# A change to a kernel

A Trainium2 kernel in Tile. Each change is traced through the code before it is run; then its result is given, and at the end why.

## The inputs

From the reference program:

~~~python
D_MODEL = 1024
BATCH = 1
SEQ = 256
DEPTH = 2
GRID_W = 64
CTX_LEN = 256
NORM_EPS = 1e-6
N_MOD = 6
RET_HEADS = 4
RET_DK = 128
RET_DV = 256
RET_QK = RET_HEADS * RET_DK
RET_V = RET_HEADS * RET_DV
RET_CHUNK = 128
ROPE_BASE = 10000.0
CONV_W = 512
CONV_K = 3
POOL_WINDOWS = (2, 4, 8, 16)
POOL_GROUPS = 4
POOL_GDIM = 128
POOL_W = POOL_GROUPS * POOL_GDIM
N_BRANCH = 3
IN_SPLITS = (RET_QK, RET_QK, RET_V, RET_V, CONV_W, CONV_W, CONV_W, POOL_W, N_BRANCH * D_MODEL)
IN_WIDTH = 2 * RET_QK + 2 * RET_V + 3 * CONV_W + POOL_W + N_BRANCH * D_MODEL
N_GROUPS = 4
EXP_PER_GROUP = 4
N_EXPERTS = N_GROUPS * EXP_PER_GROUP
TOP_K_INNER = 2
D_FF_EXPERT = 512
kernel_name = 'hybrid_retention_conv_pool_hmoe_dit'
_drawn_inputs = setup_inputs
def setup_inputs(seed: int = 0) -> dict:
    key = jax.random.key(seed)
    ks = jax.random.split(key, 26)
    f32 = jnp.float32
    def nrm(k, shape, scale):
        return jax.random.normal(k, shape, f32) * scale
    D = D_MODEL
    decay_base = jnp.log(2.0 ** jnp.arange(5, 5 + RET_HEADS, dtype=f32) - 1.0)
    return {
        'x': nrm(ks[0], (BATCH, SEQ, D), 1.0),
        'c': nrm(ks[1], (BATCH, D), 1.0),
        'ctx': nrm(ks[2], (BATCH, CTX_LEN, D), 1.0),
        'c_ctx': nrm(ks[3], (D,), 1.0),
        'w_ada': nrm(ks[4], (DEPTH, D, N_MOD * D), 0.5 * D ** -0.5),
        'b_ada': nrm(ks[5], (DEPTH, N_MOD * D), 0.02),
        'norm1': 1.0 + nrm(ks[6], (DEPTH, D), 0.05),
        'norm2': 1.0 + nrm(ks[7], (DEPTH, D), 0.05),
        'w_in': nrm(ks[8], (DEPTH, D, IN_WIDTH), D ** -0.5),
        'ret_decay': decay_base[None, None, :] + nrm(ks[9], (DEPTH, 2, RET_HEADS), 0.1),
        'conv_w': nrm(ks[10], (DEPTH, CONV_K, CONV_W), CONV_K ** -0.5),
        'pool_w': nrm(ks[11], (DEPTH, POOL_GROUPS, POOL_GDIM, POOL_GDIM), POOL_GDIM ** -0.5),
        'pool_scale': 1.0 + nrm(ks[12], (DEPTH, POOL_W), 0.1),
        'w_ret_out': nrm(ks[13], (DEPTH, RET_V, D), RET_V ** -0.5),
        'w_conv_out': nrm(ks[14], (DEPTH, CONV_W, D), CONV_W ** -0.5),
        'w_pool_out': nrm(ks[15], (DEPTH, POOL_W, D), POOL_W ** -0.5),
        'w_o': nrm(ks[16], (DEPTH, D, D), D ** -0.5),
        'w_rg': nrm(ks[17], (DEPTH, D, N_GROUPS), D ** -0.5),
        'b_rg': nrm(ks[18], (DEPTH, N_GROUPS), 0.01),
        'w_re': nrm(ks[19], (DEPTH, D, N_EXPERTS), D ** -0.5),
        'b_re': nrm(ks[20], (DEPTH, N_EXPERTS), 0.01),
        'w1': nrm(ks[21], (DEPTH, N_EXPERTS, D, D_FF_EXPERT), D ** -0.5),
        'w3': nrm(ks[22], (DEPTH, N_EXPERTS, D, D_FF_EXPERT), D ** -0.5),
        'w2': nrm(ks[23], (DEPTH, N_EXPERTS, D_FF_EXPERT, D), D_FF_EXPERT ** -0.5),
        'final_norm': 1.0 + nrm(ks[24], (D,), 0.05),
    }
def setup_inputs(seed=0):
    import zlib
    import numpy as np
    out = dict(_drawn_inputs(seed))
    spreads = {}
    factors = {'b_rg': 7.793, 'b_re': 23.523}
    for name, (base, spread) in spreads.items():
        noise = np.random.default_rng([zlib.crc32(name.encode()), seed]).standard_normal(out[name].shape)
        drawn = base * np.exp(spread * noise) if base else spread * noise
        out[name] = jnp.asarray(drawn.astype(out[name].dtype))
    for name, factor in factors.items():
        out[name] = (out[name] * factor).astype(out[name].dtype)
    return out
~~~

## The kernel

This version passes the check below. Parts that the changes do not touch are left out, as marked.

~~~python
import numpy as np
import concourse.bass as bass
import concourse.tile as tile
from concourse import mybir
F32 = mybir.dt.float32
F32R = mybir.dt.float32r
BF = mybir.dt.bfloat16
F16 = mybir.dt.float16
I32 = mybir.dt.int32
AF = mybir.ActivationFunctionType
OP = mybir.AluOpType
AX = mybir.AxisListType
PSUM = bass.MemoryType.PSUM
DRAM = bass.MemoryType.DRAM
P = 128
D = 1024
KD = D // P
S = 256
NL = 2
H = 4
FF = 512
NE = 16
EPS = 1e-6
RSCALE = float(np.float32(128.0) ** np.float32(-0.5))
WIN = (2, 4, 8, 16)
PIECES = 88
NOVF = (7, 7)
GROUPS = ((2,) * 8, (2,) * 4)
YB = (4, 2)
PRE = (2,2)
POP = (3, 3)
GTB = 5
RATE = (0.6,0.4)
RAW, SPL = 4, 4
RAWX = (10,10)
AHEAD = 1
RUN = 2
BUB = (range(22, 24), range(0))
TR = (range(20,24),range(0))
MIX = (range(8, 22), range(8, 20))
NOWSPLIT = ((), (0, 2), (0, 2), (0, 2))
V_BADA, V_N1, V_N2, V_PS, V_CW, V_BR, V_WR = 0, 96, 112, 128, 132, 144, 164
V_W = 324
C_ID, C_DC, C_FN, C_EX, C_OV, C_CV, C_SL, C_A = 0, 128, 144, 152, 168, 172, 188, 190
C_SW, C_IO, C_RC, C_RS, C_IC, C_W = 190, 318, 830, 1086, 1342, 1406
def split_tile(nc, pool, shape, src, tag, bufs):
    hi = pool.tile(shape, F32R, name=tag + "h", tag=tag + "h", bufs=bufs)
    lo = pool.tile(shape, F32R, name=tag + "l", tag=tag + "l", bufs=bufs)
    nc.scalar.copy(hi, src)
    nc.vector.tensor_sub(lo, src, hi.bitcast(F32))
    return hi, lo
def trunk(tc, io):
    nc = tc.nc
    es = []
    def pool(name, bufs=1, **kw):
        cm = tc.tile_pool(name=name, bufs=bufs, **kw)
        return cm, cm.__enter__()
    def close(cm):
        cm.__exit__(None, None, None)
    cm_c, cst = pool("const", side="right")
    cm_w, ring = pool("ring", side="right")
    cm_p, ps = pool("ps", space=PSUM)
    cm_d, dram = pool("scratch", space=DRAM)
    def mm_ps(shape, dt=F32):
        return ps.tile(shape, dt, name="mm", tag="mm", bufs=4)
    def st_ps(shape, dt=F32):
        return ps.tile(shape, dt, name="st", tag="st", bufs=2)
    def y_ps(shape, dt=F32):
        return ps.tile(shape, dt, name="yy", tag="yy", bufs=2)
    con = cst.tile([P, C_W], F32, name="con")
    vec = cst.tile([P, NL, V_W], F32, name="vec")
    pw = cst.tile([P, NL, 4, P], F32, name="pw")
    nc.sync.dma_start(con[:, :C_A], io["con"][:, :C_A])
    cv = con[:, C_CV:C_CV + 16].rearrange("p (k v) -> p k v", v=2)
    tri = cst.tile([P, 2, P], BF, name="tri")
    ident = con[:, C_ID:C_ID + P]
    swap = con[:, C_SW:C_SW + P]
    iota = con[:, C_IO:C_IO + P]
    iotan = con[:, C_IO:C_IO + 2 * S]
    ropec = con[:, C_RC:C_RC + S]
    ropes = con[:, C_RS:C_RS + S]
    invc = con[:, C_IC:C_IC + 64].rearrange("p (g c) -> p g c", g=4)
    tokid = cst.tile([P, 4], F32, name="tokid")
    def late_consts():
        nc.sync.dma_start(con[:, C_A:], io["con"][:, C_A:])
        nc.sync.dma_start(pw, io["pw"])
        nc.gpsimd.iota(tokid, pattern=[[P, 4]], base=0, channel_multiplier=1,
                       allow_small_or_imprecise_dtypes=True)
        nc.vector.tensor_scalar(tri[:, 0], iota, tokid[:, 0:1], None, op0=OP.is_gt)
        nc.vector.memset(tri[:, 1], 1.0)
    ones = cst.tile([P, 1], F32, name="ones")
    nc.vector.memset(ones, 1.0)
    neghalf = cst.tile([P, 4], F32, name="neghalf")
    nc.vector.memset(neghalf, -0.5)
    mods = [cst.tile([P, 6 * KD, 2], F32, name=f"mod{l}") for l in range(NL)]
    sc_a = [[cst.tile([P, KD, 2], F32, name=f"sca{l}{i}") for i in range(2)] for l in range(NL)]
    sv = cst.tile([P, KD, 2], F32, name="sv")
    se = cst.tile([P, KD, 2], F32, name="se")
    nc.scalar.activation(se, cv, AF.Exp, scale=-1.0)
    nc.vector.tensor_scalar(se, se, 1.0, None, op0=OP.add)
    nc.vector.reciprocal(se, se)
    nc.vector.tensor_mul(sv, cv, se)
    svr = cst.tile([P, KD, 4], F32R, name="svr")
    nc.vector.tensor_copy(svr[:, :, 0:2], sv)
    nc.vector.tensor_sub(svr[:, :, 2:4], sv, svr[:, :, 0:2].bitcast(F32))
    more = []
    turns = [0]
    def load(src):
        t = None
        if more:
            xp, n = more[-1]
            if turns[0] % (RAW + n) < n:
                t = xp.tile([P, D], F32, name="rawx", tag="rawx", bufs=n)
            turns[0] += 1
        if t is None:
            t = ring.tile([P, D], F32, name="raw", tag="raw", bufs=RAW)
        nc.sync.dma_start(t, src)
        return t
    ahead = []
    def wsplit(src):
        return split_tile(nc, ring, [P, D], ahead.pop(0) if ahead else load(src), "w", SPL)
    def mm3(out, st, mv, start, stop):
        nc.tensor.matmul(out, st[0], mv[0], start=start, stop=False)
        nc.tensor.matmul(out, st[0], mv[1], start=False, stop=False)
        nc.tensor.matmul(out, st[1], mv[0], start=False, stop=stop)
    def ada_now(g, tmp):
        n4 = 4 if NOWSPLIT[g] else 2
        p_ = mm_ps([n4, 512])
        for i in range(4):
            src = io["wada0"][g, i]
            if i in NOWSPLIT[g]:
                ops = [(svr, 4, a) for a in wsplit(src)]
            else:
                ops = [(sv, 2, load(src))]
            for k in range(2):
                kk = 2 * i + k
                for st, m, w in ops:
                    nc.tensor.matmul(p_[0:m], st[:, kk], w[:, k * 512:k * 512 + 512], start=kk == 0 and w is ops[0][2],
                                     stop=kk == KD - 1 and w is ops[-1][2], skip_group_check=True)
        r = tmp.tile([4, 512], F32, name="arow", tag="arow", bufs=2)
        nc.scalar.copy(r[0:n4], p_)
        q = st_ps([P, 4, 2])
        for c in range(4):
            nc.tensor.matmul(q[:, c], r[0:n4, c * P:(c + 1) * P], con[0:n4, C_SL:C_SL + 2], start=True, stop=True)
        n = 4 * g
        nc.vector.tensor_add(mods[0][:, n:n + 4], q, vec[:, 0, V_BADA + 2 * n:V_BADA + 2 * n + 8].rearrange(
            "p (c v) -> p c v", v=2))
    part = {}
    dones = []
    def ada(l, i):
        g, hf = divmod(i, 2)
        w = load(io["wada"][l * 48 - 16 + i]).rearrange("p (k n) -> p k n", k=4)
        if hf == 0:
            part[l] = [cst.tile([P, 256], F32, name=f"acc{v}", tag=f"acc{v}", bufs=2) for v in range(2)]
        acc = part[l]
        for v in range(2):
            for k in range(4):
                s = sv[:, 4 * hf + k, v:v + 1]
                if hf == 0 and k == 0:
                    nc.vector.tensor_scalar(acc[v], w[:, k], s, None, op0=OP.mult)
                else:
                    nc.vector.scalar_tensor_tensor(acc[v], w[:, k], s, acc[v], op0=OP.mult, op1=OP.add)
        if hf == 1:
            def done():
                q = st_ps([P, 2, 2])
                for c in range(2):
                    for v in range(2):
                        nc.tensor.matmul(q[:, c, v:v + 1], acc[v][:, c * P:(c + 1) * P], ones,
                                         start=True, stop=True)
                n = 2 * g
                nc.vector.tensor_add(mods[l][:, n:n + 2], q,
                                     vec[:, l, V_BADA + 2 * n:V_BADA + 2 * n + 4].rearrange(
                                         "p (c v) -> p c v", v=2))
            dones.append(done)
    def ada_pe(l, g, tmp):
        w = [load(io["wada"][l * 48 - 16 + 2 * g + hf]).rearrange("p (k n) -> p k n", k=4) for hf in range(2)]
        def go():
            p_ = mm_ps([2, 256])
            for k in range(KD):
                nc.tensor.matmul(p_, sv[:, k], w[k // 4][:, k % 4], start=k == 0, stop=k == KD - 1)
            r = tmp.tile([2, 256], F32, name="prow", tag="prow", bufs=2)
            nc.scalar.copy(r, p_)
            q = st_ps([P, 2, 2])
            for c in range(2):
                nc.tensor.transpose(q[:, c], r[:, c * P:(c + 1) * P], ident[0:2, 0:2])
            n = 2 * g
            nc.vector.tensor_add(mods[l][:, n:n + 2], q, vec[:, l, V_BADA + 2 * n:V_BADA + 2 * n + 4].rearrange(
                "p (c v) -> p c v", v=2))
        return go
    def ada_scale(l, i):
        v0 = (V_N1, V_N2)[i]
        nc.vector.scalar_tensor_tensor(
            sc_a[l][i], mods[l][:, (3 * i + 1) * KD:(3 * i + 2) * KD], 1.0,
            vec[:, l, v0:v0 + 16].rearrange("p (k v) -> p k v", v=2), op0=OP.add, op1=OP.mult)
    queue = []
    credit = [0.0]
    def fill(n):
        while dones:
            dones.pop(0)()
        credit[0] += n
        while credit[0] >= 1.0:
            credit[0] -= 1.0
            if queue:
                queue.pop(0)()
    def fill_all():
        while queue or dones:
            fill(1)
    def q_ada(l, groups):
        for g in groups:
            for i in range(2):
                queue.append(lambda i=2 * g + i: ada(l, i))
            if g in (7, 19):
                queue.append(lambda i=g // 12: (fill(0), ada_scale(l, i)))
    ND = 2 * S - 1
    dg = dram.tile([NL * H, 2, ND], F32, name="dg")
    dw = dram.tile([NL * H, 2, P * ND], F32, name="dw")
    def decays(tp):
        q = NL * H
        rd = con[0:q, C_DC:C_DC + 2]
        t0 = tp.tile([q, 2], F32, name="t0")
        t1 = tp.tile([q, 2], F32, name="t1")
        lg = tp.tile([q, 2], F32, name="lg")
        nc.vector.tensor_scalar(t0, rd, -1.0, None, op0=OP.mult)
        nc.vector.tensor_tensor(t0, t0, rd, op=OP.min)
        nc.scalar.activation(t1, t0, AF.Exp)
        nc.scalar.activation(t1, t1, AF.Ln, bias=1.0)
        nc.vector.tensor_scalar(t0, rd, 0.0, None, op0=OP.min)
        nc.vector.tensor_sub(lg, t0, t1)
        dl = tp.tile([q, 3, ND], F32, name="dl")
        nc.gpsimd.iota(dl[:, 0], pattern=[[1, ND]], base=1 - S, channel_multiplier=0,
                       allow_small_or_imprecise_dtypes=True)
        nc.gpsimd.tensor_scalar(dl[:, 1], dl[:, 0], 0.0, None, op0=OP.is_ge)
        nc.gpsimd.tensor_scalar(dl[:, 2], dl[:, 0], 0.0, None, op0=OP.is_le)
        ev = [tp.tile([q, 2, ND], F32, name=f"ev{i}") for i in range(2)]
        for i, sg in enumerate((1.0, -1.0)):
            nc.gpsimd.tensor_scalar(ev[i][:, 0], dl[:, 0], sg, 0.0, op0=OP.mult, op1=OP.max)
            nc.gpsimd.tensor_scalar(ev[i][:, 1], dl[:, 0], sg, float(S), op0=OP.mult, op1=OP.add)
            nc.scalar.activation(ev[i], ev[i], AF.Exp, scale=lg[:, i:i + 1])
            nc.gpsimd.tensor_tensor(ev[i][:, 0], ev[i][:, 0], dl[:, 1 + i], op=OP.mult)
        nc.gpsimd.tensor_tensor(ev[0], ev[0], ev[1], op=OP.add)
        nc.gpsimd.tensor_scalar(ev[0], ev[0], RSCALE, 0.0, op0=OP.mult, op1=OP.add)
        nc.gpsimd.dma_start(dg, ev[0])
    def spread(l, h):
        i = l * H + h
        with tc.issue_after(normed[0].ins):
            nc.scalar.dma_start(dw[i].rearrange("m (p j) -> p m j", j=ND),
                                dg[i].unsqueeze(0).to_broadcast([P, 2, ND]))
    def table(tab, l, h):
        src = dw[l * H + h, :, P - 1:P - 1 + P * (ND - 1)].rearrange("m (p j) -> p m j", j=ND - 1)
        nc.scalar.dma_start(tab, src[:, :, 0:3 * P])
    class Rms:
        def __init__(self, tmp, n):
            self.tmp, self.n, self.nt = tmp, n, n // P
            self.acc = tmp.tile([P, n], F32, name="sqa", tag="sqa", bufs=1)
        def add(self, k, x):
            if k == 0:
                nc.scalar.activation(self.acc, x, AF.Square)
                return
            sq = self.tmp.tile([P, self.n], F32, name="sq", tag="sq", bufs=2)
            nc.scalar.activation(sq, x, AF.Square)
            nc.vector.tensor_add(self.acc, self.acc, sq)
        def total(self):
            p_ = y_ps([P, 4])
            for t in range(self.nt):
                nc.tensor.matmul(p_[:, t:t + 1], self.acc[:, t * P:(t + 1) * P], ones, start=True, stop=True)
            return p_
        def column(self):
            tmp, nt = self.tmp, self.nt
            p_ = self.total()
            ms = tmp.tile([P, 4], F32, name="ms", tag="ms", bufs=1)
            nc.vector.tensor_scalar(ms[:, :nt], p_[:, :nt], 1.0 / D, EPS, op0=OP.mult, op1=OP.add)
            r = tmp.tile([P, 4], F32, name="rs", tag="rs", bufs=1)
            nc.gpsimd.tensor_tensor(r[:, :nt], ms[:, :nt], neghalf[:, :nt], op=OP.pow)
            return r
        def finish(self):
            r = self.column()
            b = st_ps([P, self.n])
            for t in range(self.nt):
                nc.tensor.transpose(b[:, t * P:(t + 1) * P], r[:, t:t + 1].to_broadcast([P, P]), ident)
            return b
    class RmsP(Rms):
        def __init__(self, tmp, work, n):
            self.tmp, self.work, self.n, self.nt = tmp, work, n, n // P
            self.acc = tmp.tile([P, 4], F32, name="sqc", tag="sqc", bufs=1)
        def add(self, k, x):
# ... lines 286 to 288 left out
            sq = self.work.tile([P, self.n], F32, name="sq", tag="sq", bufs=3)
# ... lines 290 to 294 left out
            def sums(s=self.s, k=k):
                for t in range(self.nt):
                    nc.tensor.matmul(self.p[:, t:t + 1], s[:, t * P:(t + 1) * P], ones, start=k < RUN and t == 0,
                                     stop=k == KD - 1 and t == self.nt - 1, skip_group_check=True)
# ... lines 299 to 303 left out
        def total(self):
            return self.acc
    def rstd(tmp, x, n):
        r = Rms(tmp, n)
        for k in range(KD):
            r.add(k, x[:, k])
        return r.finish()
    normed = [None]
    def mix_norm(l, tmp, hT, x, b):
        for s, n in ((0, 2),) if l < NL - 1 else ((1, 1), (0, 1)):
            for k in range(KD):
                c = slice(s * S, (s + n) * S)
                h = tmp.tile([P, n * S], F32, name="hf", tag="hf", bufs=4)
# ... lines 317 to 328 left out
    def mixers(l, xsrc, x):
        last = l == NL - 1
        N = S if last else 2 * S
# ... lines 332 to 336 left out
        def nextw(k=KD):
            while len(ready) <= AHEAD:
                i = next(piece, None)
                if i is None:
                    break
                ready.append(wsplit(io["wmix"][l, i]))
            h, lo = ready.pop(0)
            return (h.rearrange("p (k n) -> p k n", k=k), lo.rearrange("p (k n) -> p k n", k=k))
        def proj(w, act, k0, nk, lo, n, ko=0):
            p_ = mm_ps([P, n])
            for k in range(nk):
                mm3(p_, (w[0][:, k0 + k], w[1][:, k0 + k]),
                    (act[0][:, ko + k, lo:lo + n], act[1][:, ko + k, lo:lo + n]), k == 0, k == nk - 1)
            return p_
        cm_a, mixa = pool(f"mixa{l}")
        hT = [mixa.tile([P, KD, 2 * S], F32R, name=f"hT{i}") for i in range(2)]
# ... lines 353 to 356 left out
        yr = [mixb.tile([P, KD, N], F32R, name=f"yr{i}") for i in range(2)]
        yc = [mixb.tile([P, 4, N], F32R, name=f"yc{i}") for i in range(2)]
        yp = [mixb.tile([P, 4, N], F32R, name=f"yp{i}") for i in range(2)]
# ... lines 360 to 362 left out
        def unit(f, *a):
            r = f(*a)
            pos[0] += 1
            for g in side.pop(pos[0], []):
                g()
            fill(RATE[l])
            return r
        def after(d, f):
            side.setdefault(pos[0] + 1 + d, []).append(f)
        def u_qk(h, i, qk):
            lo, n = (off, N) if i == 0 else (0, 2 * S)
            p_ = proj(nextw(), hT, 0, KD, lo, n)
            o = hd.tile([P, n], F32, name="qk", tag=f"qk{i}", bufs=1)
            raw = hd.tile([P, S], F32, name="qr", tag="qr", bufs=2)
# ... lines 377 to 380 left out
            def rope():
                sw = st_ps([P, S])
                nc.tensor.matmul(sw, swap, raw, start=True, stop=True)
                t = hd.tile([P, S], F32, name="rt", tag="rt", bufs=2)
                nc.vector.tensor_mul(t, raw, ropec)
                nc.vector.tensor_mul(o[:, n - S:], sw, ropes)
                nc.vector.tensor_add(o[:, n - S:], o[:, n - S:], t)
            after(1, rope)
        def u_v(t2, wv, v):
            p_ = mm_ps([P, 2, 2 * P])
            for t in range(2):
                for k in range(KD):
                    c = slice((2 * t2 + t) * P, (2 * t2 + t + 1) * P)
                    mm3(p_[:, t], (hT[0][:, k, c], hT[1][:, k, c]),
                        (wv[k // 4][0][:, k % 4], wv[k // 4][1][:, k % 4]), k == 0, k == KD - 1)
            nc.scalar.copy(v[:, 2 * t2:2 * t2 + 2], p_)
        def u_g(e, sg):
            p_ = proj(nextw(), hT, 0, KD, off, N)
            s = hd.tile([P, N], F32, name="sg", tag=f"sg{e}", bufs=2 if last else 1)
            nc.scalar.activation(s, p_, AF.Sigmoid)
            nc.vector.tensor_mul(s, s, p_)
            sg.append(s)
        def scores(tab, qk, pr):
            q, k_ = qk
            for j in range(4):
# ... lines 406 to 408 left out
                a = hd.tile([P, n], F32, name="pr", tag=f"pr{j}", bufs=1)
# ... lines 410 to 416 left out
        def attend(h, pr, v, sg):
            yn = hd.tile([P, nt, 2 * P], F32, name="yn", tag="yn", bufs=1)
            st = hd.tile([P, nt, 6], F32, name="bs", tag="bs", bufs=2)
            mv = hd.tile([P, nt, 2], F32, name="mv", tag="mv", bufs=2)
# ... lines 421 to 433 left out
            ve = hd.tile([P, 2, nt], F32, name="ve", tag="ve", bufs=2)
# ... lines 435 to 439 left out
            def turn():
                for e in range(2):
                    p_ = st_ps([P, N])
                    for t in range(nt):
                        nc.tensor.transpose(p_[:, t * P:(t + 1) * P], yn[:, t, e * P:(e + 1) * P], ident)
                    f = hd.tile([P, N], F32, name="yf", tag="f", bufs=2)
                    nc.vector.tensor_mul(f, p_, sg[e])
                    c = 2 * h + e
                    nc.scalar.copy(yr[0][:, c], f)
                    nc.vector.tensor_sub(yr[1][:, c], f, yr[0][:, c].bitcast(F32))
            after(2, turn)
        for h in range(H):
            tab = hd.tile([P, 2, 384], F32, name="tab", tag="tab", bufs=1)
# ... lines 453 to 465 left out
            v = hd.tile([P, 4, 2 * P], F32, name="v", tag="v", bufs=1)
# ... lines 467 to 478 left out
        def u_conv(j, i, c):
            p_ = proj(nextw(), hT, 0, KD, off, N)
            if i == 0:
                cs = hd.tile([P, nst, S], F32, name="cs", tag="cs", bufs=1)
                nc.scalar.copy(cs.rearrange("p a c -> p (a c)"), p_)
                c.append(cs)
            elif i == 1:
                u = hd.tile([P, nst, S + 2], F32, name="u", tag="u", bufs=1)
# ... lines 487 to 494 left out
            else:
                f = hd.tile([P, N], F32, name="f", tag="f", bufs=2)
# ... lines 497 to 499 left out
        def u_pool(j):
            win = WIN[j]
            W = S + 16
            pu = proj(nextw(), hT, 0, KD, off, N)
            b = [hd.tile([P, nst, W], F32, name=f"b{i}", tag=f"b{i}", bufs=1) for i in range(3 if win > 2 else 2)]
# ... lines 505 to 515 left out
            f = hd.tile([P, nst, S], F32, name="pf", tag="f", bufs=2)
# ... lines 517 to 521 left out
            def mix():
                p_ = st_ps([P, N])
                nc.tensor.matmul(p_, pw[:, l, j],
                                 f.rearrange("p a c -> p (a c)"), start=True, stop=True)
                sc = vec[:, l, V_PS + j:V_PS + j + 1]
                nc.scalar.activation(yp[0][:, j], p_, AF.Copy, scale=sc)
                nc.vector.scalar_tensor_tensor(yp[1][:, j], p_, sc, yp[0][:, j].bitcast(F32),
                                               op0=OP.mult, op1=OP.subtract)
# ... lines 530 to 541 left out
        mT = [mp.tile([P, KD, N], F32R, name=f"mT{i}") for i in range(2)]
        cm_h, gp = pool(f"gate{l}")
        for n in range(KD):
            acc = None
            for br in range(3):
                p_ = proj(nextw(), hT, 0, KD, off, N)
                s = gp.tile([P, N], F32, name="sig", tag=f"sig{br}", bufs=1)
                nc.scalar.activation(s, p_, AF.Sigmoid)
                fill(RATE[l])
                if br == 0:
                    o_ = proj(nextw(), yr, 0, KD, 0, N)
# ... lines 553 to 557 left out
                if br == 1:
                    fill(RATE[l])
                nc.vector.tensor_mul(s, s, o_)
                if acc is not None:
# ... lines 562 to 568 left out
        if x is None:
# ... lines 570 to 572 left out
            x["t"] = xp.tile([P, KD, 2 * S], F32, name="xT")
# ... lines 574 to 581 left out
        aw = tmp.tile([P, nst, KD, 20], F32, name="aw")
        brow = tmp.tile([P, nst, D], F32, name="brow")
        lb = tmp.tile([P, nst, 20], F32, name="lb")
# ... lines 585 to 601 left out
        xs = tmp.tile([P, nt, D], F32, name="xs")
        def chunk(n):
# ... lines 604 to 609 left out
            xa = tmp.tile([P, N], F32, name="xa", tag="xa", bufs=2)
# ... lines 611 to 622 left out
        for n in range(KD):
            p_ = proj(nextw(), mT, 0, KD, 0, N)
            more.append((rx, RAWX[l]))
            while len(early) < min(RAWX[l], PRE[l] * (n + 1)):
                early.append(load(io["wmoe"][(l,) + order[len(early)]]))
            more.pop()
# ... lines 629 to 637 left out
        x["ada"] = [ada_pe(l, g, mo) for g in BUB[l]]
        more.append((rx, RAWX[l]))
        ahead.extend(early)
        x.update(rms=rms, lp=lp, lb=lb, xs=xs, brow=brow)
# ... lines 642 to 644 left out
    def members(l, u):
        return [u, u + NE // 2] if l == NL - 1 else [u]
    def experts(l):
        return [e for u in range(NE // len(members(l, 0))) for e in members(l, u)]
    def moe(l, xd):
        xt = xd["t"]
        last = l == NL - 1
        N = S if last else 2 * S
# ... lines 653 to 655 left out
        NM = len(members(l, 0))
        NU = NE // NM
        x = xt[:, :, off:]
        mo, tmp, gx = xd["mo"], xd["tmp"], xd["gx"]
        h2d = dram.tile([N, D], F32, name=f"h2d{l}")
        exc = [mo.tile([P, nt, NE], F32, name=f"exc{j}") for j in range(2)]
        tw = [mo.tile([P, nt, 3], F32, name=f"tw{j}") for j in range(2)]
        rj = [mo.tile([P, nt], F32, name=f"rj{j}") for j in range(2)]
        cnt = mo.tile([P, NE], F32, name="cnt")
        slot = mo.tile([P, 3, NU], F32, name="slot")
        idx = mo.tile([P, NU], I32, name="idx")
        wsl = mo.tile([P, NU], F32, name="wsl")
        capt = [mo.tile([P, nt], F32, name=f"capt{j}") for j in range(2)]
        own_ = mo.tile([P, 2, NU], F32, name="own_")
        cap = mo.tile([P, NE], F32, name="cap")
        ovs = mo.tile([P, 8, 3], F32, name="ovs")
        tbl = mo.tile([1, 8], I32, name="tbl")
        r_ = xd["rms"].column()
        lg_ = tmp.tile([P, nt, 20], F32, name="lgt")
# ... lines 675 to 683 left out
        def tt(shape, name):
            return tmp.tile(shape, F32, name=name)
        prio = con[:, C_OV:C_OV + 4]
        def first_max(src, name):
            m = tt([P, nt], name + "m")
            nc.vector.tensor_reduce(m, src, axis=AX.X, op=OP.max)
            o = tt([P, nt, 4], name + "o")
            nc.vector.tensor_tensor(o, src, m.unsqueeze(2).to_broadcast([P, nt, 4]), op=OP.is_equal)
            nc.vector.tensor_tensor(o, o, prio.unsqueeze(1).to_broadcast([P, nt, 4]), op=OP.mult)
            f = tt([P, nt], name + "f")
            nc.vector.tensor_reduce(f, o, axis=AX.X, op=OP.max)
            nc.vector.tensor_tensor(o, o, f.unsqueeze(2).to_broadcast([P, nt, 4]), op=OP.is_equal)
            return m, o
# ... lines 697 to 707 left out
        mb = tmp.tile([P, nt, NE], BF, name="mb")
# ... lines 709 to 718 left out
        def of_choice(out, j, v):
            r = tmp.tile([P, nt, NE], F32, name="rr", tag="rr", bufs=2)
            nc.vector.tensor_tensor(r, v, exc[j], op=OP.mult)
            nc.vector.tensor_reduce(out, r, axis=AX.X, op=OP.add)
# ... lines 723 to 726 left out
        if NM == 2:
            lim = tmp.tile([P, NE], F32, name="lim")
            pos = tmp.tile([P, nt, NE], F32, name="pos")
            fits = tmp.tile([P, nt, NE], F32, name="fits")
# ... lines 731 to 737 left out
            pj = [tmp.tile([P, nt], F32, name=f"pj{j}") for j in range(2)]
# ... lines 739 to 741 left out
        def places(pl, num, r):
            sl = [pl.tile([P, nt, P], F32R, name=f"sl{j}") for j in range(2)]
            for j in range(2):
                for t in range(nt):
                    nc.vector.tensor_scalar(sl[j][:, t], num, r[j][:, t:t + 1], None, op0=OP.is_equal)
            return sl
        def slots(sl, movs, n):
            p_ = y_ps([P, n])
            terms = [(j, t, m) for m in movs for j in range(2) for t in range(nt)]
            for i, (j, t, m) in enumerate(terms):
                nc.tensor.matmul(p_, sl[j][:, t], m(j, t), start=i == 0, stop=i == len(terms) - 1)
            return p_
        def main_slots(sl, i):
            return slots(sl, [lambda j, t, m=m: mov[j][:, t, i, m * NU:m * NU + NU] for m in range(NM)], NU)
        mov = [tmp.tile([P, nt, 3, NE], F32R, name=f"mov{j}") for j in range(2)]
        def fill_mov(i):
            for j in range(2):
                nc.vector.tensor_tensor(mov[j][:, :, i], exc[j], tw[j][:, :, i:i + 1].to_broadcast([P, nt, NE]),
                                        op=OP.mult)
# ... lines 761 to 780 left out
        for j, w in enumerate((w1, w2)):
            hi = tmp.tile([P, nt], F32R, name="wh", tag="wh", bufs=2)
# ... lines 783 to 791 left out
        if NM == 2:
# ... lines 793 to 796 left out
            used = tmp.tile([P, NU], F32, name="used")
# ... lines 798 to 804 left out
        def gather(ix, xf):
            g = gx.tile([P, D], F32, name="g", tag="g", bufs=1)
            nc.gpsimd.indirect_dma_start(out=g, out_offset=None, in_=h2d,
                                         in_offset=bass.IndirectOffsetOnAxis(ap=ix, axis=0))
            X = [gx.tile([P, KD, P], F32R, name=f"X{i}", tag=f"X{i}", bufs=2) for i in range(2)]
            def turn_x():
                for f2 in range(2):
                    p_ = st_ps([P, 4, P])
                    for f in range(4):
                        nc.tensor.transpose(p_[:, f], g[:, (4 * f2 + f) * P:(4 * f2 + f + 1) * P], ident)
                    c = slice(4 * f2, 4 * f2 + 4)
                    nc.scalar.copy(X[0][:, c], p_)
                    nc.vector.tensor_sub(X[1][:, c], p_, X[0][:, c].bitcast(F32))
            GT = gx.tile([P, N], F32R, name="GT", tag="GT", bufs=GTB)
            nc.gpsimd.tensor_scalar(GT, iotan[:, :N], xf, None, op0=OP.is_equal)
            return X, GT, turn_x
        def hidden(src, m, X):
            p_ = mm_ps([P, FF])
            for q in range(4):
                w = wsplit(src(4 * m + q))
                w = [a.rearrange("p (k n) -> p k n", k=2) for a in w]
                for k in range(2):
                    kk = 2 * q + k
                    mm3(p_, (X[0][:, kk], X[1][:, kk]), (w[0][:, k], w[1][:, k]), kk == 0, kk == KD - 1)
                step()
            return p_
        def gated(h1, h3, mine=None):
            a = ex_.tile([P, FF], F32, name="a", tag="a", bufs=1)
            nc.scalar.activation(a, h1, AF.Silu)
            if mine is None:
                nc.vector.tensor_mul(a, a, h3)
            else:
                nc.vector.scalar_tensor_tensor(a, a, mine, h3, op0=OP.mult, op1=OP.mult)
            return a
        def turn(a):
            p_ = st_ps([P, 4, P])
            for f in range(4):
                nc.tensor.transpose(p_[:, f], a[:, f * P:(f + 1) * P], ident)
            return split_tile(nc, ex_, [P, 4, P], p_, "aT", 1)
        def down(yp_, src, aT, ws, first=True, final=True, halves=False):
            if final:
                y = [ex_.tile([P, D], F32R, name=f"y{i}", tag=f"y{i}", bufs=YB[l]) for i in range(2)]
            def out(n):
                c = slice(n * 512, n * 512 + 512)
                nc.scalar.activation(y[0][:, c], yp_[n], AF.Copy, scale=ws)
                nc.vector.scalar_tensor_tensor(y[1][:, c], yp_[n], ws, y[0][:, c].bitcast(F32),
                                               op0=OP.mult, op1=OP.subtract)
            def piece(f, w, n):
                c = slice(n * 512, n * 512 + 512)
                mm3(yp_[n], (aT[0][:, f], aT[1][:, f]), (w[0][:, c], w[1][:, c]), first and f == 0, final and f == 3)
# ... lines 855 to 889 left out
        def step():
            calls[0] += 1
            if between and (calls[0] % POP[l] == 0 or calls[0] > 12 * (NE - 1)):
                between.pop(0)()
        def overflow_table():
            e16 = con[:, C_EX:C_EX + 16]
            over = [ex_.tile([P, nt], F32, name=f"over{j}") for j in range(2)]
# ... lines 897 to 905 left out
            nq = ex_.tile([P, 3, NE], F32, name="nq")
            for q in range(3):
                nc.vector.tensor_scalar(nq[:, q], cnt, float(P * q), None, op0=OP.is_gt)
            no = ex_.tile([P, NE], F32, name="no")
            nc.vector.tensor_add(no, nq[:, 0], nq[:, 1])
            nc.vector.tensor_add(no, no, nq[:, 2])
            run = [ex_.tile([P, NE], F32, name=f"run{i}") for i in range(2)]
# ... lines 913 to 918 left out
            base = ex_.tile([P, NE], F32, name="base")
            nc.vector.tensor_sub(base, run[i], no)
            bio = iota[:, :8].unsqueeze(2).to_broadcast([P, 8, NE])
            own = ex_.tile([P, 8, NE], F32, name="own")
            own2 = ex_.tile([P, 8, NE], F32, name="own2")
# ... lines 924 to 927 left out
            eb = ex_.tile([P, 8], F32, name="eb")
# ... lines 929 to 932 left out
            for j in range(2):
                q = ex_.tile([P, 3, nt], F32, name=f"oq{j}")
                for i in range(3):
                    nc.vector.tensor_scalar(q[:, i], over[j], P * i - 0.5, None, op0=OP.is_gt)
                qs = ex_.tile([P, nt], F32, name=f"oqs{j}")
                nc.vector.tensor_add(qs, q[:, 0], q[:, 1])
                nc.vector.tensor_add(qs, qs, q[:, 2])
                r = ex_.tile([P, nt], F32, name=f"or{j}")
# ... lines 941 to 943 left out
                eb_ = ex_.tile([P, nt, NE], F32, name="eb_", tag="eb_", bufs=1)
                nc.vector.tensor_tensor(eb_, exc[j], base.unsqueeze(1).to_broadcast([P, nt, NE]), op=OP.mult)
                b = ex_.tile([P, nt], F32, name="ob", tag="ob", bufs=2)
# ... lines 947 to 950 left out
                ob = ex_.tile([P, nt, 8], F32, name="ohb", tag="ohb", bufs=2)
                nc.vector.tensor_tensor(ob, iota[:, :8].unsqueeze(1).to_broadcast([P, nt, 8]),
                                        b.unsqueeze(2).to_broadcast([P, nt, 8]), op=OP.is_equal)
                m_ = ex_.tile([P, nt, 8, 3], F32R, name=f"om{j}")
# ... lines 955 to 960 left out
        def block(u):
            return gather(idx[:, u:u + 1], slot[:, 0, u:u + 1])
        def source(e):
            return lambda i: io["wmoe"][l, e, i]
# ... lines 965 to 972 left out
        for i, (u, m, e) in enumerate(seq):
# ... lines 974 to 994 left out
            if i == 1:
                overflow_table()
        go = [] if last else [ada_pe(1, g, mo) for g in TR[0]]
        after = RmsP(xd["fin"], ex_, N)
        for f_ in scatter(group, after):
# ... lines 1000 to 1003 left out
        with tc.For_i(0, r) as it:
            ev = nc.sync.value_load(tbl[:, bass.ds(it + 1, 1)], min_val=0, max_val=NE - 1)
            cur = ex_.tile([P, 3], F32, name="cur", tag="cur", bufs=1)
            nc.vector.tensor_copy(cur, ovs[:, bass.ds(it, 1)].rearrange("p a c -> p (a c)"))
            ci = ex_.tile([P, 1], I32, name="ci", tag="ci", bufs=1)
            nc.vector.tensor_copy(ci, cur[:, 0:1])
            cw = ex_.tile([P, 1], F32, name="cw", tag="cw", bufs=1)
# ... lines 1011 to 1024 left out
    def src0(tmp, hT):
        x = tmp.tile([P, KD, 2 * S], F32, name="x0")
        nc.sync.dma_start(vec, io["vec"])
        decays(tmp)
        more.append((tmp, RAWX[0]))
        ada_now(0, tmp)
        nc.sync.dma_start(x, io["xT"])
# ... lines 1032 to 1039 left out
        mix_norm(0, tmp, hT, x, None)
        q_ada(0, MIX[0])
        q_ada(1, range(8))
    x = mixers(0, src0, None)
    rms1 = moe(0, x)
    def src1(tmp, hT):
        more.append((tmp, 8))
        go = [ada_pe(1, g, tmp) for g in TR[1]]
        more.pop()
        mix_norm(1, tmp, hT, x["t"], rms1.finish())
        for f in go:
            f()
        q_ada(1, MIX[1])
    mixers(1, src1, x)
    rms2 = moe(1, x)
# ... lines 1055 to 1057 left out
    for k4 in range(0, KD, 4):
        o = tmp.tile([P, 4, S], F32, name="o", tag="o", bufs=2)
# ... lines 1060 to 1067 left out
def _cols(v):
    return np.swapaxes(v.reshape(v.shape[:-1] + (-1, P)), -1, -2)
def _fm(w):
    k, n = w.shape[-2:]
    w = w.reshape(w.shape[:-2] + (k // P, P, n // P, P))
    m = w.ndim
    w = np.transpose(w, tuple(range(m - 4)) + (m - 2, m - 3, m - 4, m - 1))
    return w.reshape(w.shape[:-2] + (k,))
def _layout(i):
# ... lines 1077 to 1086 left out
    def two(v):
        return np.repeat(np.transpose(_cols(v), (1, 0, 2)), 2, axis=-1)
# ... lines 1089 to 1125 left out
    col = np.tile(np.arange(64, dtype=f), rows)
# ... lines 1127 to 1137 left out
    con[0:4, C_SL:C_SL + 2] = np.tile(np.eye(2, dtype=f), (2, 1))
# ... lines 1139 to 1143 left out
def kernel(**inputs):
# ... lines 1145 to 1148 left out
    for name, v in _layout(inputs).items():
        arrays[f"in_{name}_dram"] = v
        io[name] = nc.dram_tensor(f"in_{name}_dram", v.shape, mybir.dt.from_np(v.dtype), kind="ExternalInput").ap()
    io["out"] = nc.dram_tensor("out_0_dram", (P, KD, S), F32, kind="ExternalOutput").ap()
# ... lines 1153 to 1158 left out
~~~

## The check

Each version is built for the chip and then run in the instruction-level simulator with its race detector on. The run must end, and the outputs must be finite and agree with the reference within bounds. A version can fail by a data race, a semaphore race, a deadlock, NaN or inf, wrong values, a read of memory that it has not written, or a refusal by the build. The simulator fills memory that was never written with NaN and refuses most reads of bytes that still belong to an earlier tile. Tile gives a tile its slot at its first write; tiles of one tag take their slots in the order in which the code first writes them, while other ready work may be reordered; a deadlock over slots is found when the kernel is built.

## Change 1, to the kernel above

~~~diff
--- before.py
+++ after.py
@@ -27,17 +27,17 @@
 NOVF = (7, 7)
 GROUPS = ((2,) * 8, (2,) * 4)
 YB = (4, 2)
-PRE = (2,2)
+PRE = (2,3)
 POP = (3, 3)
 GTB = 5
-RATE = (0.6,0.4)
+RATE = (0.6,0.5)
 RAW, SPL = 4, 4
-RAWX = (10,10)
+RAWX = (10, 12)
 AHEAD = 1
 RUN = 2
 BUB = (range(22, 24), range(0))
-TR = (range(20,24),range(0))
-MIX = (range(8, 22), range(8, 20))
+TR = (range(20,24),range(8,10))
+MIX = (range(8, 22), range(12,20))
 NOWSPLIT = ((), (0, 2), (0, 2), (0, 2))
 V_BADA, V_N1, V_N2, V_PS, V_CW, V_BR, V_WR = 0, 96, 112, 128, 132, 144, 164
 V_W = 324
~~~

### Trace

1. The hunk holds five edits.
 - PRE[1] goes 2 to 3: the rate of `early` loads in mixers(1).
 - RATE[1] goes 0.4 to 0.5: credit per `fill`.
 - RAWX[1] goes 10 to 12: tag "rawx" in `rx`, and the modulus in `load`.
 - TR[1] goes range(0) to range(8,10): two `ada_pe` calls in src1, touching tmp, PSUM "mm" and "st", and mods[1].
 - MIX[1] goes range(8,20) to range(12,20): the last `q_ada` of layer 1.

2. PRE and RAWX. `while len(early) < min(RAWX[l], PRE[l] * (n + 1))` gives 3 tiles at n=0, 6 at n=1 and 12 from n=3 to n=7. All are held until `ahead.extend(early)` and the later `wsplit` pops. Before, the counts were 2, 4 and so on, reaching 10 at n=4.

3. Could held tiles starve "raw"? `turns[0] % (RAW + n) < n` sends 12 of each 16 turns to rawx and 4 to the ring's "raw". Twelve consecutive turns may include 0 to 4 ring turns. Four held raw tiles would block the later wmix loads of the same n loop, whose progress precedes the pops. The residue depends on the `load` calls made while `more` is non-empty. Lines around these loads are left out, so the residue cannot be formed. This stays a possible deadlock, not an established one.

4. Space. RAWX[1] adds 2 × 4096 = 8 KiB per partition to rx. In src1, `more.append((tmp, 8))` previously had no load before `more.pop()`; now four loads come between them. Pool openings around those phases are left out, so the total cannot be formed.

5. RATE[1]. `fill` pops only while `queue` is non-empty, and 0.5 merely speeds draining. The queue is shorter as well: 8 groups × 2 items plus the g=19 scale, against 12 groups × 2 plus one. This closes on `if queue:`.

6. TR[1]. `go = [ada_pe(1, g, tmp) for g in TR[1]]` runs g=8 and g=9, loading wada indices 1·48−16+16 = 48, 49 and 50, 51. The closures run after mix_norm. Each makes a [2,256] PSUM tile (1 KiB, one bank), with start at k=0 and stop at k=7. The copy to `r` is ScalarE from PSUM; the transposes of [2,128] use ident[0:2,0:2]. The add reads one PSUM input, q, and vec from SBUF. These are legal forms: the Trainium skill allows VectorE one PSUM tensor input. g=8 writes mods[1] columns 16 and 17; g=9 writes 18 and 19.

7. Does layer 1 still receive all 24 groups? `n = 2 * g` and `mods[l][:, n:n + 2]` mean 24 groups fill 6·KD = 48 columns.
 - `q_ada(1, range(8))` in src0: columns 0 to 15.
 - TR[1] = 8, 9: columns 16 to 19.
 - MIX[1] = 12 to 19: columns 24 to 39.
 - TR[0] = 20 to 23, through `ada_pe(1, g, mo)` in moe(0): columns 40 to 47.
 - BUB[1] = range(0): none.

 Groups 10 and 11 appear nowhere, so columns 20 to 23 are not written. Before, MIX[1] began at 8 and the set was exact. `ada_now` writes only mods[0].

8. Are those columns consumed? The six thirds of KD columns are shift, scale, gate for each half: `ada_scale` takes columns 8 to 15 and 32 to 39 as scales. Columns 16 to 23 are then the mixer's gate, eight columns for eight feature blocks. The consuming line lies in the last `for n in range(KD)` loop of `mixers`, partly left out; the residual of blocks n=4 to 7 in layer 1 is where the gate applies. Without a writer, `fill_all` cannot supply it either, as nothing queues 10 or 11.

9. What do those bytes hold? `mods` are tiles of pool "const", opened first and kept open, with default one buffer and their own names. No earlier tile owned that slot, so nothing stale is there; the memory was never written, which the simulator fills with NaN. Groups 0 to 7 are written first, so the tile has a slot and no missing-slot refusal follows. NaN × projection enters xT blocks 4 to 7, then the Square sums of norm2, hence every token of layer 1.

10. Other moved reads: sc_a[1][1] still comes after groups 16 to 19, since `if g in (7, 19)` fires at 19 inside MIX[1]. That closes.

11. Weighing: the gap at groups 10 and 11 is certain on every schedule. The raw starvation and space growth are only possible, though either would be met at build time. The never-written columns surface as NaN in layer 1's residual, rather than as bytes of another tile. Forecast: NaN on the way.

Verdict before the run: it produces NaN or inf (chance of passing: 3 in 100).

### Result

The version read memory that it had not written, or went out of bounds.

~~~text
RuntimeError: Attempt to read data for sbuf tensor mod1_77 (id: 14) accessed memory that's uninitialized
~~~

## Trying a fix

Step 7 found this fault: mod1_77 (id: 14) is evidently `mods[1]`, whose columns 20 to 23 lost groups 10 and 11 when `MIX[1]` began at 12. The simulator refused the uninitialized read itself. Starting `MIX[1]` at 10 restores both and keeps the shift into `TR[1]`.

~~~diff
--- before.py
+++ after.py
@@ -38,5 +38,5 @@
 BUB = (range(22, 24), range(0))
 TR = (range(20,24),range(8,10))
-MIX = (range(8, 22), range(12,20))
+MIX = (range(8, 22), range(10,20))
 NOWSPLIT = ((), (0, 2), (0, 2), (0, 2))
 V_BADA, V_N1, V_N2, V_PS, V_CW, V_BR, V_WR = 0, 96, 112, 128, 132, 144, 164
~~~

Groups 0 to 7, 8 to 9, 10 to 19 and 20 to 23 then fill all 48 columns once. The queue grows by four loads to 21 items, below the 25 of the passing version, at a higher rate. `TR[1]`, the slot counts and the tile sizes stay as in a version that was built, so space and slots probably hold. What remains is a wrong value or race behind the stopped run, which seems unlikely. Chance of passing: 90 in 100.

The patched version passed the check.

The run confirms that with groups 10 and 11 back in the queue the missing columns are written and the build, the race detector and the values hold; it was not run on a chip. The patch cures the fault, adding no wait beyond the restored work. It gives up part of the change: `MIX[1]` sheds groups 8 and 9, not 8 to 11. No run tested the `PRE`, `RAWX` or `RATE` edits alone.

## Why change 1 failed

The rule that decides comes from the code and the check: every column of a modulation tile needs a writer before it is read, and a read finds no default in a column that no group wrote. Before the change, `MIX[1] = range(8, 20)` queued every group between those of `q_ada(1, range(8))` and those of `TR[0]`. A chip would be harmed too: by the code nothing ever writes those gate values, so the result would rest on leftover bytes (not run).

The trace in hindsight. The cause was right, but the trace's words for the form were not. Step 7 decided it, and the recount agrees. Step 9, "NaN × projection enters xT blocks 4 to 7", and step 11, "surface as NaN in layer 1's residual", missed that the simulator refuses the read itself, before any NaN spreads. Step 8's reader rested on a loop of `mixers` which is partly left out. The open doubts of steps 3 and 4, slot starvation and space, are settled for change 1 by its own build: either would have stopped the build, and this version got as far as the read in the simulator. The patched version, which keeps `PRE`, `RAWX`, `RATE` and `TR[1]` as changed but queues four more loads, passed as well.

To carry over. When a change moves group ranges among several constants that feed one tile, list which producer writes each group and check that together they cover every column that is read, before looking at slots or timing.
